# A change to a kernel

A Trainium2 kernel in raw Bass. Each change is traced through the code before it is run; then its result is given, and at the end why.

## The inputs

From the reference program:

~~~python
D_MODEL = 1024
BATCH = 1
SEQ = 256
DEPTH = 1
D_RNN = 1024
RNN_BLOCKS = 8
RNN_BLOCK_W = D_RNN // RNN_BLOCKS
CONV_W = 4
LRU_C = 8.0
N_HEADS = 8
HEAD_DIM = 128
D_ATTN = N_HEADS * HEAD_DIM
ROT_DIM = HEAD_DIM // 4
ROPE_THETA = 500000.0
DILATED_GROUPS = ((128, 1), (512, 4), (2048, 16))
NEG_INF = -1e30
IN_WIDTHS = (D_RNN, D_RNN, D_ATTN, D_ATTN, D_ATTN, D_ATTN, D_MODEL, D_MODEL)
D_IN = sum(IN_WIDTHS)
IN_SPLITS = [int(s) for s in np.cumsum(IN_WIDTHS)[:-1]]
NORM_EPS = 1e-6
DEPTH_2 = 2
PLE_DIM = 256
D_FF = 2816
EPS = 1e-6
ROPE_THETA_2 = 10000.0
RET_THETA = 10000.0
N_NORMS = 7
A_HEADS = 4
A_DK = 128
A_DV = 128
A_CHUNK = 64
B_Q_HEADS = 8
B_KV_HEADS = 2
B_HEAD_DIM = 64
B_WINDOW = 128
B_BLOCK = 128
C_HEADS = 4
C_DK = 256
C_DV = 512
C_CHUNK = 128
N_EVEN = (DEPTH_2 + 1) // 2
N_ODD = DEPTH_2 // 2
A_KW = A_HEADS * A_DK
A_VW = A_HEADS * A_DV
B_QW = B_Q_HEADS * B_HEAD_DIM
B_KW = B_KV_HEADS * B_HEAD_DIM
EVEN_IN = 2 * A_KW + 2 * A_VW + B_QW + 2 * B_KW
def setup_inputs(seed=0):
    out = dict(first_inputs(seed))
    for name, value in second_inputs(seed + 1).items():
        if name != "x":
            out[name + "_2"] = value
    return out
def setup_inputs(seed=0):
    import zlib
    import numpy as np
    out = dict(_drawn_inputs(seed))
    spreads = {}
    factors = {'g_norm': 8.0,
     'b_mod': 4.484,
     'b_gate': 27.388,
     'conv_b': 7.419,
     'b_a': 63.762,
     'b_x': 50.495,
     'hgrn_lb_2': 6.031}
    for name, (base, spread) in spreads.items():
        noise = np.random.default_rng([zlib.crc32(name.encode()), seed]).standard_normal(out[name].shape)
        drawn = base * np.exp(spread * noise) if base else spread * noise
        out[name] = __import__('jax').numpy.asarray(drawn.astype(out[name].dtype))
    for name, factor in factors.items():
        out[name] = (out[name] * factor).astype(out[name].dtype)
    return out
~~~

## The kernel

This version passes the check below. Parts that the changes do not touch are left out, as marked.

~~~python
import math
from contextlib import ExitStack
import numpy as np
import concourse.bass as bass
from concourse import mybir
from concourse.alu_op_type import AluOpType as ALU
F32 = mybir.dt.float32
F32R = mybir.dt.float32r
I32 = mybir.dt.int32
ACT = mybir.ActivationFunctionType
AX_X = mybir.AxisListType.X
P = 128
SEQ, D = 256, 1024
TOK = SEQ // P
KC = D // P
UNIT = 2048
RING = 4
BANK = 512
EPS = 1e-6
NEG = -1e30
HEADS, HD = 8, 128
ROT1 = HD // 4
CONV_W = 4
LRU_C = 8.0
FF = 2816
FF_TILES = FF // 256
FF_FIRST, FF_LAST = 2, FF_TILES - 1
FF_LOOPS = (FF_LAST - FF_FIRST) // 2 - 1
FF_CHUNKS = FF // P
PLE = 256
A_HEADS, A_CHUNK = 4, 64
B_HEADS, B_HD, B_KV = 8, 64, 2
C_HEADS, C_DK, C_DV = 4, 256, 512
FREQ1, FREQB, FREQC = ROT1 // 2, B_HD // 2, C_DK // 2
FREQS = FREQ1 + FREQB + FREQC
ROPE1 = slice(0, FREQ1)
ROPEB = slice(FREQ1, FREQ1 + FREQB)
ROPEC = slice(FREQ1 + FREQB, FREQS)
N_MOD1, N_MOD2 = 8, 4
U_IN, U_OUT = 32, 12
U_GATE = 20
U_FFN_IN, U_FFN_OUT = 2 * FF_TILES, FF_CHUNKS // 2
U_EVEN_OUT, U_EVEN, U_ODD_IN, U_ODD_OUT = 4, 17, 24, 8
U_TOTAL = U_IN + U_OUT + 4 * (U_FFN_IN + U_FFN_OUT) + U_EVEN + U_ODD_IN + U_ODD_OUT + 2 * 4
R_TOTAL = U_TOTAL + N_MOD1 + N_MOD2
def raw_of(u):
    return u + N_MOD1 + (N_MOD2 if u >= U_GATE else 0)
def loads_of(u):
    return raw_of(u) - N_MOD1
G_XZ0, G_Q, G_K, G_V, G_ZA, G_XZ1, G_GR, G_GA, G_OA, G_OR, G_WO = range(11)
SLOTS = 8 * 11
HEAD_SLOT = 38
CONV = ((11, 12, 13), (51, 52, 53))
GATE_R, GATE_I, DECAY, GATED = (17, 57), (20, 59), (20, 60), (21, 61)
RECURRENCE, KEPT, MULT, SCAN = (25, 61), (25, 65), (27, 67), (28, 67)
# ... lines 56 to 63 stand in the diff
SWA_MIXES = (15, 17, 20, 22)
ODD_Q, ODD_K, ODD_G0, ODD_G1, ODD_V0, ODD_V1, ODD_O0, ODD_O1 = range(8)
RET_TURNS, RET_MIXES = (43, 48, 52, 57), (38, 43, 48, 52)
RET_SQUARES, RET_OUT = (39, 44, 48, 53), (41, 46, 50, 55)
ODD_TURNS = {7: 0, 12: 1, 15: 0, 20: 1}
ODD_HEADS = {23: (0, 1), 25: (2, 3)}
COL, _at = {}, 0
for _name, _n in (("c", 8), ("g_norm", 8), ("b_mod", 16), ("conv_w", 32), ("conv_b", 8), ("b_a", 8),
                  ("b_x", 8), ("lam", 8), ("lb", 8)):
    COL[_name] = _at
    _at += _n
N_COLS = _at
SETUP = N_COLS + 8 + FREQS + P
def build(nc, io):
    with ExitStack() as ctx:
        def sem(name):
            return ctx.enter_context(nc.semaphore(name))
        base = [(nc.sbuf_usable_end - nc.sbuf_bytes_remaining + 31) // 32 * 32]
        def placed(name, shape, dtype, at):
            return nc.alloc_sbuf_tensor_at(name, shape, dtype, offset=at)
        def sb(name, shape, dtype=F32):
            at = base[0]
            base[0] += (4 * int(np.prod(shape[1:])) + 31) // 32 * 32
            assert base[0] <= nc.sbuf_usable_end, (name, base[0], nc.sbuf_usable_end)
            return placed(name, shape, dtype, at)
        raw = sb("raw", [P, RING, UNIT])
        whi = sb("whi", [P, RING, UNIT], F32R)
        wlo = sb("wlo", [P, RING, UNIT], F32R)
        mod_raw = placed("mod_raw", [P, N_MOD1, UNIT], F32, base[0] - 8 * RING * UNIT)
        h = sb("h", [P, TOK, D])
        xn = sb("xn", [P, TOK, D])
        feeds = sb("feeds", [P, 2, KC, SEQ], F32R)
        feed_hi, feed_lo = feeds[:, 0, :, :], feeds[:, 1, :, :]
        g_at = base[0]
        gpre = sb("gpre", [P, D])
        gpost = sb("gpost", [P, D])
        bgate = placed("bgate", [P, 2 * D], F32, g_at)
        sin_t = sb("sin_t", [P, TOK, FREQS])
        cos_t = sb("cos_t", [P, TOK, FREQS])
        c_act = sb("c_act", [P, KC])
        mod = sb("mod", [P, 16])
        scale_g = sb("scale_g", [P, KC])
        sp8 = sb("sp8", [P, KC])
        nsp8 = sb("nsp8", [P, KC])
        lb = sb("lb", [P, A_HEADS])
        om_lb = sb("om_lb", [P, A_HEADS])
        lb_m1 = sb("lb_m1", [P, A_HEADS])
        pos_f = sb("pos_f", [P, 4])
        mhalf = sb("mhalf", [P, A_HEADS])
# ... lines 113 to 128 left out
        tiny = sb("tiny", [P, 10, KC])
# ... lines 130 to 161 left out
        sz = sb("sz", [P, KC, SEQ])
        full = placed("full", [P, KC, SEQ], F32, sz_at)
# ... lines 164 to 181 left out
        ones = sb("ones", [P, P])
# ... lines 183 to 226 left out
        qcT = sb("qcT", [P, KC, SEQ])
        kcT = sb("kcT", [P, KC, SEQ])
        feed2_hi = placed("feed2_hi", [P, KC, SEQ], F32R, pool_at)
        feed2_lo = placed("feed2_lo", [P, KC, SEQ], F32R, pool_at + 4 * KC * SEQ)
# ... lines 231 to 235 left out
        acc = [ctx.enter_context(nc.psum_tensor(f"acc{t}", [P, 2 * BANK], F32)) for t in range(TOK)]
# ... lines 237 to 241 left out
        loaded = [sem(f"loaded{i}") for i in range(RING)]
# ... lines 243 to 246 left out
        hi_ready = sem("hi_ready")
# ... lines 248 to 251 left out
        mod_columns = sem("mod_columns")
        shift_part, scale_part = sem("shift_part"), sem("scale_part")
        columns_read = sem("columns_read")
# ... lines 255 to 285 left out
        gate_zeroed, gate_bias = sem("gate_zeroed"), sem("gate_bias")
        gateb_ready, gateb_moved = sem("gateb_ready"), sem("gateb_moved")
        silu_done = sem("silu_done")
        v_ready = sem("v_ready")
        ret_mixed, ret_taken = sem("ret_mixed"), sem("ret_taken")
        aux_ready, aux_read = sem("aux_ready"), sem("aux_read")
        f_sig, logs_ready, b_ready = sem("f_sig"), sem("logs_ready"), sem("b_ready")
        ea_ready, ebd_in, keys_ready = sem("ea_ready"), sem("ebd_in"), sem("keys_ready")
        sink_in, sink_exp = sem("sink_in"), sem("sink_exp")
        even_consts, swa_scored, swa_max, swa_p = sem("even_consts"), sem("swa_scored"), sem("swa_max"), sem("swa_p")
        swa_mixed, pt_ready, q_silu, hgrn_out = sem("swa_mixed"), sem("pt_ready"), sem("q_silu"), sem("hgrn_out")
        sq_ready, sqm_ready, rstdm_ready, silu_ready, gated = (
            sem("sq_ready"), sem("sqm_ready"), sem("rstdm_ready"), sem("silu_ready"), sem("gated"))
        gate_scaled, hid_made, hid_split = sem("gate_scaled"), sem("hid_made"), sem("hid_split")
        rest_copied = sem("rest_copied")
        ple_gate, ple_mul, ple_hi, ple_lo = sem("ple_gate"), sem("ple_mul"), sem("ple_hi"), sem("ple_lo")
        ple_done, ple_out = sem("ple_done"), sem("ple_out")
        def lanes(t):
            return slice(P * t, P * t + P)
        def wait_rest(engine, u, it=None):
            engine.wait_ge(lo_ready, u + 1 if it is None else it * RING + (u + 1))
        def mod_source(half, r):
            pair, part = r // 2, slice(D * (r % 2), D * (r % 2) + D)
            if half == 0:
                return mod_raw[:, pair, part]
            return mod_raw[:, RING + 2 + pair, part] if pair < 2 else mod_more[:, pair - 2, part]
        def by_kind(ap, half):
            return ap.rearrange("p (s f) -> p s f", s=2)[:, :, 4 * half:4 * half + 4]
        def mod_count(half, r):
            return half * len(MOD_DVE[0]) + MOD_DVE[half].index(r) + 1
        MODS_USED = len(MOD_DVE[0]) + len(MOD_DVE[1])
        def wait_gate_used(engine, r):
            engine.wait_ge(mod_used, MODS_USED + r + 1)
        def by_two(ap):
            return ap.rearrange("p (i n) -> p i n", i=2)
        def chunks(ap, n=4):
            return [ap[:, P * i:P * i + P] for i in range(n)]
        gates_at = []
        block = ctx.enter_context(nc.Block())
        @block.scalar
        def _(act):
            n = {"u": 0, "e": [0, 0], "first": 0, "used": 0, "tb": 0, "ss": 0, "h": 0, "ple": 0, "mix": 0, "pre": 0,
                 "scaled": 0, "made": 0}
            def hi(times=1, it=None):
                for _ in range(times):
                    u = n["u"]
                    n["u"] += 1
                    if u >= U_TOTAL:
                        return
# ... lines 335 to 341 stand in the diff
                    act.activation(whi[:, u % RING, :], raw[:, u % RING, :], ACT.Copy).then_inc(hi_ready, 1)
            def sums(t, units=RING, it=None):
                n["e"][t] += 1
                if t == 0:
                    n["first"] += 1
                    act.wait_ge(first_sums, n["first"] if it is None else it + n["first"])
                else:
                    n["used"] += units
                    act.wait_ge(unit_used, n["used"] if it is None else it * RING + n["used"])
            def mix():
                n["mix"] += 1
                act.wait_ge(mix_ready, n["mix"])
            def square_sum(src, junk):
                i = n["ss"] % 4
                n["ss"] += 1
                act.activation(junk, src, ACT.Square, accum_out=ss[:, i:i + 1]).then_inc(ss_ready, 1)
            def pre_square(t, junk):
                act.activation(junk, h[:, t, :], ACT.Square, accum_out=pre_ss[:, t:t + 1]).then_inc(pre_sums, 1)
            def pre_scale(t):
                n["pre"] += 1
                act.wait_ge(pre_rstd, n["pre"])
            def next_turn(it=None):
                b, k = n["tb"] % 2, n["tb"] // 2
                n["tb"] += 1
                act.wait_ge(turned[b], (0 if it is None else it) + (k + 1))
                return b
            def feed(dst, t, parts=2):
                for i in range(parts):
                    b = next_turn()
                    act.activation(dst[:, 4 * i:4 * i + 4, lanes(t)],
                                   turn[:, b, :].rearrange("p (c s) -> p c s", c=4), ACT.Copy).then_inc(fed_hi, 1)
            def after_h():
                n["h"] += 1
                act.wait_ge(h_ready, n["h"])
            def load_gains(dst, src, signal):
                act.dma_start(dst[:, :], src.partition_broadcast(P)).then_inc(signal, 16)
            def first_rows():
                act.wait_ge(rstd_ready, 1)
                act.activation(xn[:, 0, :], h[:, 0, :], ACT.Copy, scale=rs[:, 0:1]).then_inc(x_staged[0], 1)
            def first_feed(half, t):
                b = next_turn()
                act.wait_ge(mod_done, half + 1)
                for c in range(4):
                    f = 4 * half + c
                    act.activation(full[:, f, lanes(t)], turn[:, b, P * c:P * c + P], ACT.Identity,
                                   bias=mod[:, f:f + 1], scale=scale_g[:, f:f + 1])\
                        .then_inc(moved[b] if c == 3 else first_full, 1)
                act.wait_ge(first_full, 3 * (2 * half + t + 1))
                act.wait_ge(moved[b], half + 1)
                part = (slice(None), slice(4 * half, 4 * half + 4), lanes(t))
                act.activation(feed_hi[part], full[part], ACT.Copy).then_inc(fed_hi, 1)
            act.wait_ge(setup_loaded, 16)
            act.activation(c_act[:, :], cols[:, COL["c"]:COL["c"] + KC], ACT.Silu).then_inc(c_ready, 1)
            act.wait_ge(x_loaded[0], 16)
            square_sum(h[:, 0, :], xn[:, 0, :])
# ... lines 397 to 403 stand in the diff
            first_feed(1, 0)
            hi()
            first_feed(1, 1)
            def block1_sums(g, t):
                if g in (G_Q, G_K):
                    sums(t)
                    act.activation(xn[:, t, :], acc[t][:, :], ACT.Copy).then_inc(acc_free[t], 1)
                elif g == G_V:
                    sums(t)
                    act.activation(v1[:, t, :], acc[t][:, :], ACT.Copy).then_inc(acc_free[t], 1)
                elif g in (G_XZ0, G_XZ1):
                    sums(t)
                    act.activation(xn[:, t, 0:BANK], acc[t][:, 0:BANK], ACT.Copy).then_inc(staged_act, 1)
                    act.activation(xn[:, t, BANK:D], acc[t][:, BANK:D], ACT.Silu).then_inc(acc_free[t], 1)
                elif g == G_ZA:
                    sums(t)
                    act.activation(yat[:, t, :], acc[t][:, :], ACT.Silu).then_inc(acc_free[t], 1)
                elif g in (G_GR, G_GA):
                    sums(t)
                    act.wait_ge(acc_free[t], n["e"][t])
                    dst = sgr if g == G_GR else sga
                    act.activation(dst[:, t, :], dst[:, t, :], ACT.Sigmoid).then_inc(gates_ready, 1)
                elif g == G_OA:
                    sums(t)
                    act.wait_ge(rnn_out, 2)
                    act.activation(feed_hi[:, :, lanes(t)], sz[:, :, lanes(t)], ACT.Copy).then_inc(rnn_fed_hi, 1)
                elif g == G_OR:
                    sums(t)
                elif g == G_WO:
                    sums(t)
                    after_h()
                    square_sum(h[:, t, :], xn[:, t, :])
            def block1_turned(g, t):
                if g in (G_Q, G_K):
                    n["tb"] += 1
                    b = next_turn()
                    dst = qT if g == G_Q else kT
                    act.activation(dst[:, 4:8, lanes(t)], turn[:, b, :].rearrange("p (c s) -> p c s", c=4),
                                   ACT.Copy).then_inc(moved[b], 1)
                elif g in (G_XZ0, G_XZ1):
                    b = next_turn()
                    if g == G_XZ1 and t == 0:
                        act.wait_ge(rnn_out, 1)
                    act.activation(xr[:, :, CONV_W - 1 + P * t:CONV_W - 1 + P * t + P],
                                   turn[:, b, :].rearrange("p (c s) -> p c s", c=4), ACT.Copy).then_inc(moved[b], 1)
                    n["tb"] += 1
                    if t == TOK - 1:
                        half = 0 if g == G_XZ0 else 1
                        act.wait_ge(moved[b], n["tb"] // 2)
                        act.wait_ge(pads_ready, 1)
                        for c in range(4):
# ... lines 455 to 498 left out
            for s in range(SLOTS + 1):
                g, j = s // 8, s % 8
                if s == SLOTS:
                    hi()
                if s == HEAD_SLOT + 2 * (HEADS - 1):
                    head_exp(HEADS - 1)
                if s == 8 * (G_GA + 1):
                    hi()
# ... lines 507 to 517 left out
                if j in (5, 6, 7) or (j == 0 and 0 < s < SLOTS and g != G_GA + 1):
                    hi()
# ... lines 520 to 554 left out
            def ffn(second, layer):
# ... lines 556 to 577 left out
                def tile_hi(j, it=None):
                    n["made"] += 1
                    act.wait_ge(hid_made, n["made"] if it is None else it * 2 + n["made"])
                    at = slice(2 * j, 2 * j + 2) if it is None else bass.ds(it * 4 + 2 * j, 2)
                    act.activation(hid_hi[:, at, :], hid[:, :, 0, :], ACT.Copy).then_inc(fed_hi, 1)
                def tile_done(j, it=None):
                    hi(1, it)
                    tile_rest(1, it)
                    hi(1, it)
# ... lines 587 to 618 left out
                hi(3)
                n["tb"] += 1
                hidden(0)
                hi()
# ... lines 623 to 638 left out
                hi(3)
                if not second and layer == 0:
                    embed(0)
                hi()
                hi(3)
                for t in range(TOK):
                    sums(t, units=U_FFN_OUT)
                    square_sum(acc[t][:, :], xn[:, t, :])
                    if t == 0:
                        hi()
# ... lines 649 to 652 left out
                    if t == 0:
                        hi(3)
            def embedding(layer):
# ... lines 656 to 673 left out
                hi(2)
                if not layer:
# ... lines 676 to 679 left out
                    hi()
                    square_half(0)
                else:
                    hi()
# ... lines 684 to 693 left out
                hi()
            def mixer_end(units, junk):
                for t in range(TOK):
                    sums(t, units)
                    square_sum(acc[t][:, :], xn[:, t, :])
                    if t == 0:
                        hi()
# ... lines 701 to 703 left out
                    if t == 0:
                        hi(3)
            def even():
# ... lines 707 to 771 left out
                hi(2)
                embed(1)
                hi()
                evacuate_swa(1)
                hi()
                probs(0)
                forget_query(0)
                hi()
                probs_turned(0)
                probs(1)
                hi()
                hi()
# ... lines 784 to 786 left out
                hi()
# ... lines 788 to 798 left out
                hi()
# ... lines 800 to 807 left out
                hi(2)
# ... lines 809 to 813 left out
                hi()
# ... lines 815 to 823 left out
                hi()
                fed("h0", 0, 0)
                hi()
# ... lines 827 to 829 left out
                hi()
                feed(feed_hi, 0)
                hi()
# ... lines 833 to 836 left out
                hi()
                after_h()
                pre_square(1, ymix[:, 1, :])
            def odd():
# ... lines 841 to 866 left out
                for s in range(8 * ODD_O1 + 2):
# ... lines 868 to 875 left out
                    if s == 53:
                        hi()
# ... lines 878 to 881 left out
                    if s != 53 and g < ODD_O1 and j in (5, 6, 7) or j == 0 and g:
                        hi()
# ... lines 884 to 899 left out
        def _(sp):
# ... lines 901 to 907 left out
            sp.dma_start(raw[:, 0, :], io["units"][N_MOD1]).then_inc(loaded[0], 16)
            sp.dma_start(mod_raw[:, RING + 2, :], io["units"][4]).then_inc(mod_loaded[4], 16)
            sp.dma_start(raw[:, 1, :], io["units"][N_MOD1 + 1]).then_inc(loaded[1], 16)
# ... lines 911 to 913 left out
            for j in (2, 3):
                sp.dma_start(raw[:, j, :], io["units"][N_MOD1 + j]).then_inc(loaded[j], 16)
# ... lines 916 to 919 left out
            with sp.Fori(0, U_GATE // RING - 1) as it:
                for j in range(RING):
                    wait_rest(sp, j, it)
                    sp.dma_start(raw[:, j, :], io["units"][bass.ds(it * RING + (N_MOD1 + RING + j), 1)][0])\
                        .then_inc(loaded[j], 16)
            for j in range(N_MOD2):
                wait_rest(sp, U_GATE - RING + j)
                sp.dma_start(raw[:, j, :], io["units"][N_MOD1 + U_GATE + j]).then_inc(loaded[j], 16)
            for j in range(RING):
                wait_gate_used(sp, j)
                sp.dma_start(raw[:, j, :], io["units"][raw_of(U_GATE) + j]).then_inc(loaded[j], 16)
            with sp.Fori(0, U_TOTAL // RING - U_GATE // RING - 1) as it:
                for j in range(RING):
                    wait_rest(sp, U_GATE + j, it)
                    sp.dma_start(raw[:, j, :], io["units"][bass.ds(it * RING + (raw_of(U_GATE) + RING + j), 1)][0])\
                        .then_inc(loaded[j], 16)
            for u in range(U_TOTAL // RING * RING, U_TOTAL):
                wait_rest(sp, u - RING)
                sp.dma_start(raw[:, u % RING, :], io["units"][raw_of(u)]).then_inc(loaded[u % RING], 16)
# ... lines 939 to 946 left out
        def _(pool):
# ... lines 948 to 952 left out
            def rstd(times=1):
                for _ in range(times):
# ... lines 955 to 988 left out
            pool.memset(ones[:, :], 1.0)
# ... lines 990 to 1023 left out
        def _(dve):
# ... lines 1025 to 1032 left out
            def lo(times=1, it=None):
                for _ in range(times):
# ... lines 1035 to 1038 left out
                    dve.wait_ge(hi_ready, u + 1 if it is None else it * RING + (u + 1))
                    dve.tensor_tensor(wlo[:, u % RING, :], raw[:, u % RING, :],
                                      whi[:, u % RING, :].bitcast(F32), ALU.subtract).then_inc(lo_ready, 1)
# ... lines 1042 to 1093 left out
                    ins = dve.scalar_tensor_tensor(h[:, t, halves[half]], out[:, halves[half]], r, h[:, t, halves[half]],
                                                   ALU.mult, ALU.add)
                    if not next_norm:
                        ins.then_inc(normed, 1)
                    else:
                        if half == 0:
                            mark(ins)
                            settle()
                        else:
                            ins.then_inc(h_ready, 1)
                            n["h"] += 1
                            dve.wait_ge(h_ready, n["h"])
                        pre(t, half)
            def rotate(t, heads, half, table, a, b, width):
                x = xn[:, t, 0:heads * width].rearrange("p (a d) -> p a d", a=heads)[:, :, 0:2 * half]\
                    .rearrange("p a (i f) -> p a i f", i=2)
                cos4 = cos_t[:, t, table].rearrange("p (a i f) -> p a i f", a=1, i=1)
                sin3 = sin_t[:, t, table].rearrange("p (a f) -> p a f", a=1)
                mark(dve.tensor_tensor(a[:, :, :, :], x, cos4.to_broadcast([P, heads, 2, half]), ALU.mult))
                mark(dve.scalar_tensor_tensor(b[:, :, 0, :], x[:, :, 1, :], -1.0,
                                              sin3.to_broadcast([P, heads, half]), ALU.mult, ALU.mult))
                mark(dve.tensor_tensor(b[:, :, 1, :], x[:, :, 0, :], sin3.to_broadcast([P, heads, half]), ALU.mult))
                settle()
                dve.tensor_tensor(x, a[:, :, :, :], b[:, :, :, :], ALU.add).then_inc(staged_dve, 1)
            dve.wait_ge(setup_loaded, 16)
            lam = cols[:, COL["lam"]:COL["lam"] + KC]
            mark(dve.tensor_scalar(tiny[:, 0, :], lam, -1.0, None, ALU.mult))
            settle()
            dve.tensor_tensor(tiny[:, 1, :], tiny[:, 0, :], lam, ALU.max).then_inc(lam_abs, 1)
            dve.tensor_tensor(tiny[:, 9, 0:A_HEADS], cols[:, COL["lb"]:COL["lb"] + A_HEADS],
                              cols[:, COL["lb"] + A_HEADS:COL["lb"] + 2 * A_HEADS], ALU.subtract).then_inc(lam_abs, 1)
            n["rs"] += 1
            def mod_products(half, rows):
                dst, kinds = mod_part[:, D * half:D * half + D], ((0, BANK), (BANK, D))
                for r in rows:
                    dve.wait_ge(mod_loaded[4 * half + r // 2], 16)
                    src, c = mod_source(half, r), c_act[:, r:r + 1]
                    if r == MOD_DVE[half][0]:
                        dve.tensor_scalar(dst, src, c, None, ALU.mult).then_inc(mod_used, 1)
                    elif r < KC - 1:
                        dve.scalar_tensor_tensor(dst, src, c, dst, ALU.mult, ALU.add).then_inc(mod_used, 1)
                    else:
                        for (a, b), signal in zip(kinds, (shift_part, mod_used)):
                            dve.scalar_tensor_tensor(dst[:, a:b], src[:, a:b], c, dst[:, a:b], ALU.mult, ALU.add)\
                                .then_inc(signal, 1)
                    if r < KC - 1:
                        dve.wait_ge(mod_used, mod_count(half, r))
            def mod_begun(half):
                seen = len(MOD_PE[0]) * half
# ... lines 1143 to 1149 stand in the diff
                    if i < len(MOD_PE[half]) - 1:
                        mark(ins)
                        settle()
                    else:
                        ins.then_inc(columns_read, 1)
                dve.wait_ge(columns_read, half + 1)
            def mod_ended(half):
                dve.wait_ge(mod_summed, half + 1)
                mark(dve.tensor_tensor(by_kind(mod[:, :], half),
                                       aux[:, 1, KC * half:KC * half + KC].rearrange("p (s f) -> p s f", s=2),
                                       by_kind(mod[:, :], half), ALU.add))
                settle()
                part = slice(4 * half, 4 * half + 4)
                dve.scalar_tensor_tensor(scale_g[:, part], mod[:, KC + 4 * half:KC + 4 * half + 4], 1.0,
                                         cols[:, COL["g_norm"] + 4 * half:COL["g_norm"] + 4 * half + 4],
                                         ALU.add, ALU.mult).then_inc(mod_done, 1)
            def first_rest(half, t):
                n["tb"] += 1
                n["fed"] += 1
                dve.wait_ge(fed_hi, n["fed"])
                part = (slice(None), slice(4 * half, 4 * half + 4), lanes(t))
                dve.tensor_tensor(feed_lo[part], full[part], feed_hi[part].bitcast(F32), ALU.subtract)\
                    .then_inc(first_fed, 1)
            dve.wait_ge(c_ready, 1)
            mod_products(0, MOD_DVE[0])
            mod_begun(0)
# ... lines 1176 to 1183 stand in the diff
            mod_begun(1)
            lo()
            mod_ended(1)
            dve.wait_ge(mod_used, MODS_USED)
            lo()
            first_rest(1, 0)
            lo()
            first_rest(1, 1)
            def angles():
                mark(dve.tensor_copy(pos_f[:, :], pos_i[:, 0:4]))
                settle()
                for t in range(TOK):
                    mark(dve.tensor_scalar(ang[:, t, ROPE1], invf[:, ROPE1], pos_f[:, t:t + 1], None, ALU.mult))
                    mark(dve.tensor_scalar(ang[:, t, FREQ1:], invf[:, FREQ1:], pos_f[:, TOK + t:TOK + t + 1], None,
                                           ALU.mult))
                settle()
            def reduced(table, shift):
                two_pi, parts = 2 * math.pi, []
                rest = two_pi
                for _ in range(3):
                    scale = 2.0 ** (7 - math.floor(math.log2(rest)))
                    parts.append(math.floor(rest * scale) / scale)
                    rest -= parts[-1]
                parts.append(rest)
                big = 1.5 * 2.0 ** 23
                mark(dve.tensor_scalar(trn[:, :, :], ang[:, :, :], 1.0 / two_pi, shift, ALU.mult, ALU.add))
                settle()
                mark(dve.tensor_scalar(trn[:, :, :], trn[:, :, :], big, big, ALU.add, ALU.subtract))
                settle()
                src = ang
                for part in parts:
                    mark(dve.scalar_tensor_tensor(red[:, :, :], trn[:, :, :], -part, src[:, :, :], ALU.mult, ALU.add))
                    settle()
                    src = red
                if shift:
                    mark(dve.tensor_scalar(red[:, :, :], red[:, :, :], math.pi / 2, None, ALU.add))
                    settle()
                dve.tensor_scalar(table[:, :, :], red[:, :, :], 3.1415925, -3.1415925, ALU.min, ALU.max)\
                    .then_inc(angles_ready, 1)
            def small_columns():
                dve.wait_ge(lam_exp, 1)
                e, z, z2, q = (tiny[:, k, :] for k in (2, 5, 6, 7))
                mark(dve.tensor_scalar(z, e, 2.0, None, ALU.add))
                settle()
                mark(dve.reciprocal(z, z))
                settle()
                mark(dve.tensor_tensor(z, z, e, ALU.mult))
                settle()
                mark(dve.tensor_tensor(z2, z, z, ALU.mult))
# ... lines 1233 to 1271 left out
            def block1_sums(g, t):
# ... lines 1273 to 1278 left out
                elif g in (G_GR, G_GA):
                    sums(t)
                    dve.wait_ge(scores_ready, HEADS)
                    dst, at = (sgr, 0) if g == G_GR else (sga, D)
                    dve.tensor_tensor(dst[:, t, :], acc[t][:, :], bgate[:, at:at + D], ALU.add)\
# ... lines 1284 to 1404 left out
            for s in range(SLOTS + 1):
# ... lines 1406 to 1451 left out
                if s in MOD2_UNITS:
                    r = MOD2_UNITS.index(s)
                    dve.wait_ge(gate_bias, 16)
                    dve.wait_ge(loaded[r], 16 * (U_GATE // RING + 1))
                    for c in range(2):
                        ins = dve.scalar_tensor_tensor(gate_part[:, :], raw[:, r, D * c:D * c + D],
# ... lines 1458 to 1469 left out
            def ffn(second, layer):
# ... lines 1471 to 1502 left out
                def tile_lo(j, it=None):
                    n["fed"] += 1
                    dve.wait_ge(fed_hi, n["fed"] if it is None else it * 2 + n["fed"])
                    at = slice(2 * j, 2 * j + 2) if it is None else bass.ds(it * 4 + 2 * j, 2)
                    dve.tensor_tensor(hid_lo[:, at, :], hid[:, :, 0, :], hid_hi[:, at, :].bitcast(F32), ALU.subtract)\
# ... lines 1508 to 1860 left out
        def _(pe):
# ... lines 1862 to 1873 left out
            def wide(u, i, t, it=None):
                s, out = u % RING, acc[t][:, BANK * (i // 2):BANK * (i // 2) + BANK]
                for k in range(4):
                    c, w = 4 * (i % 2) + k, slice(BANK * k, BANK * k + BANK)
                    rounded(out, feed_hi[:, c, lanes(t)], feed_lo[:, c, lanes(t)], whi[:, s, w], c == 0)
                rest(u, t, it)
                for k in range(4):
                    c, w = 4 * (i % 2) + k, slice(BANK * k, BANK * k + BANK)
                    last = pe.matmul(out, feed_hi[:, c, lanes(t)], wlo[:, s, w], start=False, stop=c == KC - 1)
                return last
            def narrow(u, t):
                s, out = u % RING, acc[t][:, BANK:BANK + 256]
                for c in range(KC):
                    rounded(out, feed_hi[:, c, lanes(t)], feed_lo[:, c, lanes(t)], whi[:, s, 256 * c:256 * c + 256], c == 0)
                rest(u, t)
                for c in range(KC):
                    last = pe.matmul(out, feed_hi[:, c, lanes(t)], wlo[:, s, 256 * c:256 * c + 256], start=False,
                                     stop=c == KC - 1)
                return last
            def deep(u, i, t, xh, xl, chunk, first, last):
                s = u % RING
                for k in range(2):
                    for half in range(2):
                        w = slice(D * k + BANK * half, D * k + BANK * half + BANK)
                        rounded(acc[t][:, BANK * half:BANK * half + BANK], xh[:, chunk + k, lanes(t)],
                                xl[:, chunk + k, lanes(t)], whi[:, s, w], first and k == 0)
# ... lines 1900 to 1906 left out
            def unit(u, t, it=None):
                if t == 0:
                    pe.wait_ge(hi_ready, u + 1 if it is None else it * RING + (u + 1))
# ... lines 1910 to 1916 left out
                    ins.then_inc(first_sums, 1)
            def turns(parts, it=None):
                b, k = n["tb"] % 2, n["tb"] // 2
                n["tb"] += 1
                if k:
                    pe.wait_ge(moved[b], k if it is None else it + k)
                for i, part in enumerate(parts):
                    last = pe.transpose(turn[:, b, P * i:P * i + P], part, ident[:, :])
                last.then_inc(turned[b], 1)
            def all_moved(it=None):
                for use in (n["tb"] - 1, n["tb"] - 2):
                    pe.wait_ge(moved[use % 2], use // 2 + 1 if it is None else it + (use // 2 + 1))
            def feed_rows(rows, signal=None, name=None):
                if signal is not None:
                    n[name] += 1
                    pe.wait_ge(signal, n[name])
                turns(chunks(rows[:, 0:BANK]))
                turns(chunks(rows[:, BANK:D]))
            def feed_normed(rows):
                for half in (rows[:, 0:BANK], rows[:, BANK:D]):
                    n["normed"] += 1
                    pe.wait_ge(normed, n["normed"])
                    turns(chunks(half))
            def hooked(count, i, t):
                return i == (count - 2 if count == RING and t == 1 else count - 1)
            def group_wide(kinds, hooks, it=None):
                u0 = n["u"]
                n["u"] += len(kinds)
                for t in range(TOK):
                    ready(t, it)
                    for i, kind in enumerate(kinds):
                        if hooked(len(kinds), i, t):
                            hooks[t]()
                        unit(u0 + i, t, it)
                        ins = wide(u0 + i, i, t, it) if kind == "wide" else narrow(u0 + i, t)
                        ends(ins, t, i == len(kinds) - 1)
                    if t == 0 and len(kinds) and hooks[2] is not None:
                        hooks[2]()
            def group_deep(count, xh, xl, chunk, first, last, hooks):
                u0 = n["u"]
                n["u"] += count
                for t in range(TOK):
                    if first:
                        ready(t)
                    for i in range(count):
                        if hooked(count, i, t) and hooks[t] is not None:
                            hooks[t]()
                        unit(u0 + i, t)
                        ins = deep(u0 + i, i, t, xh, xl, chunk + 2 * i, first and i == 0, last and i == count - 1)
# ... lines 1966 to 1978 stand in the diff
                for f in range(KC):
                    if f == KC // 2:
                        pe.wait_ge(mod_used, mod_count(half, KC - 1))
                    at = KC * half + f
                    last = pe.matmul(aux[:, 1, at:at + 1], mod_part[:, D * half + P * f:D * half + P * f + P],
                                     ones[:, 0:1], start=True, stop=True)
                last.then_inc(mod_summed, 1)
            def first_turns(half, t):
                pe.wait_ge(x_staged[t], 1)
                turns(chunks(xn[:, t, BANK * half:BANK * half + BANK]))
            def wide_part(u, i, t, rest):
                s = u % RING
                for k in range(4):
                    c = 4 * (i % 2) + k
                    w, out = slice(BANK * k, BANK * k + BANK), acc[t][:, BANK * (i // 2):BANK * (i // 2) + BANK]
                    if rest:
                        last = pe.matmul(out, feed_hi[:, c, lanes(t)], wlo[:, s, w], start=False, stop=False)
                    else:
# ... lines 1997 to 2015 stand in the diff
            wide_part(1, 2, 0, False)
            mod_sums(1)
            wide_part(1, 2, 1, False)
            pe.wait_ge(lo_ready, 2)
            for t in range(TOK):
                ends(wide_part(1, 2, t, True), t, False)
            keys_turned = []
            def block1_turns(g, t):
                if g in (G_Q, G_K):
                    feed_rows(xn[:, t, :], staged_dve, "dve")
                    if g == G_K and t == 1:
                        keys_turned.append(n["tb"] // 2)
                elif g in (G_XZ0, G_XZ1):
                    n["act"] += 1
                    pe.wait_ge(staged_act, n["act"])
                    turns(chunks(xn[:, t, 0:BANK]))
                    pe.wait_ge(acc_free[t], g + 1)
                    turns(chunks(xn[:, t, BANK:D]))
                elif g == G_GA:
                    pe.wait_ge(mixed_read, HEADS)
                    feed_rows(yat[:, t, :])
                elif g == G_OR:
                    feed_rows(xn[:, t, :], staged_dve, "dve")
                elif g == G_WO:
                    feed_normed(xn[:, t, :])
            def gates(half, which):
                pe.wait_ge(block1_loaded, 16 * 4)
                pe.wait_ge(conv_done, half + 1)
                for pair in range(2):
                    b, k = n["tb"] % 2, n["tb"] // 2
                    n["tb"] += 1
                    pe.wait_ge(moved[b], k)
                    for c in range(2):
                        last = pe.matmul(turn[:, b, SEQ * c:SEQ * c + SEQ], w_ax[:, half, which, 2 * pair + c, :],
                                         xc[:, 2 * pair + c, :], start=True, stop=True)
                    last.then_inc(turned[b], 1)
            def head_scores(i):
                if i == 0:
                    for b in range(2):
                        pe.wait_ge(moved[b], keys_turned[0])
                else:
                    pe.wait_ge(scores_read, i)
                if i >= 2:
                    pe.wait_ge(mixed_read, i - 1)
                pe.matmul(aux[:, 0, 0:P], qT[:, i, 0:P], kT[:, i, 0:P], start=True, stop=True)
                pe.matmul(aux[:, 0, P:3 * P], qT[:, i, P:SEQ], kT[:, i, :], start=True, stop=True)\
                    .then_inc(scores_ready, 1)
            def head_turns(i):
                pe.wait_ge(probs_ready, i + 1)
# ... lines 2065 to 2082 left out
            for s in range(4, SLOTS):
# ... lines 2084 to 2099 left out
                if s == GATEB_SLOT:
                    pe.wait_ge(mixed_read, HEADS)
                    wait_gate_used(pe, N_MOD2 - 1)
                    for b in range(2):
                        last = pe.matmul(aux[:, b, :], ones[:, :], gate_part[:, BANK * b:BANK * b + BANK],
# ... lines 2105 to 2124 left out
            def ffn(second, layer):
# ... lines 2126 to 2131 left out
                def turned_unit(u, half, c, it):
                    s = u % RING
                    for b in range(2):
                        both = acc[c][:, BANK * b:BANK * b + BANK]
                        for k in range(4):
                            kc, at = 4 * half + k, BANK * k + SEQ * b + P * c
                            pe.matmul(both, whi[:, s, at:at + P], feeds[:, :, kc, :], start=kc == 0, stop=False)
                        if b == 0:
                            rest(u, c, it)
                        for k in range(4):
                            kc, at = 4 * half + k, BANK * k + SEQ * b + P * c
                            ins = pe.matmul(both[:, 0:SEQ], wlo[:, s, at:at + P], feed_hi[:, kc, :], start=False,
                                            stop=kc == KC - 1)
# ... lines 2145 to 2163 left out
                with pe.Fori(0, FF_LOOPS) as it:
                    for _ in range(2):
# ... lines 2166 to 2177 left out
            def embedding(layer):
# ... lines 2179 to 2193 left out
                if layer:
                    for half in range(2):
                        for i in range(RING):
                            s = (u0 + i) % RING
                            for k in range(2):
                                w = slice(D * k + BANK * half, D * k + BANK * half + BANK)
                                ins = three(acc[1][:, BANK * half:BANK * half + BANK], feed_hi[:, 2 * i + k, lanes(1)],
                                            feed_lo[:, 2 * i + k, lanes(1)], whi[:, s, w], wlo[:, s, w],
# ... lines 2202 to 2208 left out
            def even():
# ... lines 2210 to 2231 left out
                def swa_scores(k):
# ... lines 2233 to 2240 left out
                    for cols, q, keys in ((slice(0, P), slice(0, P), slice(0, P)),
                                          (slice(P, 3 * P), slice(P, 2 * P), slice(0, 2 * P))):
                        for j in range(2):
                            at = slice(B_HD * j, B_HD * j + B_HD)
                            last = pe.matmul(aux[:, j, cols], qbT[at, k, q], kbT[at, keys], start=False,
# ... lines 2246 to 2293 left out
                def embed(u, t):
                    s = u % RING
                    for k in range(2):
                        for half in range(2):
                            w = slice(D * k + BANK * half, D * k + BANK * half + BANK)
                            done = three(aux[:, half, :], pT_hi[0][:, k, lanes(t)], pT_lo[0][:, k, lanes(t)],
                                         whi[:, s, w], wlo[:, s, w], k == 0, k == 1)
# ... lines 2301 to 2307 left out
                swa, hgrn = ([[(kind, at + k, k, t) for k in range(2)] for t in range(TOK)]
                             for kind, at in (("out_swa", 13), ("out_hgrn", 15)))
# ... lines 2310 to 2453 left out
def constants():
# ... lines 2455 to 2460 left out
    count = ((c - s >= 0) & (c - s <= 128)).astype(np.int64)
    for r in (4, 16):
        count += (c - s >= 0) & ((c - s) % r == 0)
    bias1 = np.where(count > 0, np.log(np.maximum(count, 1)), NEG)
# ... lines 2465 to 2478 left out
def kernel(**inputs):
# ... lines 2480 to 2486 left out
    half = [slice(0, BANK), slice(BANK, D)]
# ... lines 2488 to 2498 left out
    even_kv = even_in[:, 5 * kw:].reshape(KC, P, 256).transpose(1, 0, 2).reshape(1, P, UNIT)
# ... lines 2500 to 2545 left out
~~~

## The check

Each version is built for the chip and then run in the instruction-level simulator with its race detector on. The run must end, and the outputs must be finite and agree with the reference within bounds. A version can fail by a data race, a semaphore race, a deadlock, NaN or inf, wrong values, a read of memory that it has not written, or a refusal by the build. The simulator fills memory that was never written with NaN and refuses most reads of bytes that still belong to an earlier tile.

## Change 1, to the kernel above

~~~diff
--- before.py
+++ after.py
@@ -56,8 +56,8 @@
 TABLES_SLOT, PARAMETERS_SLOT, COLUMNS_SLOT = 10, 12, 18
 MOD2_SLOT, MOD2_UNITS, GATEB_SLOT = 30, (33, 34, 35, 36), 74
 FIRST_ORDER = ((0, 0), (0, 1), (1, 0), (1, 1), (2, 0), (3, 0), (2, 1), (3, 1))
-MOD_PE = ((0, 2), (0,))
-MOD_DVE = ((1, 3, 4, 5, 6, 7), (1, 2, 3, 4, 5, 6, 7))
+MOD_PE = ((0, 2, 4), (0,))
+MOD_DVE = ((1, 3, 5, 6, 7), (1, 2, 3, 4, 5, 6, 7))
 EVEN_TURNS = ("q0 k0 q1 k1 f0 g0 p0 p4 p1 p5 f1 g1 p2 p6 p3 p7 s0 s1 h0 h1").split()
 SWA_SCORES = (11, 13, 15, 17)
 SWA_TURNS = (14, 16, 19, 21)
@@ -335,7 +335,7 @@
                     more = 0 if it is None else it
                     act.wait_ge(loaded[u % RING], more * 16 + 16 * (loads_of(u) // RING + 1))
                     if u < RING:
-                        act.wait_ge(mod_columns, min(u + 1, 2))
+                        act.wait_ge(mod_columns, min(u + 1, 3))
                         act.wait_ge(mod_used, mod_count(0, 2 * u + 1))
                     else:
                         act.wait_ge(unit_used, more * RING + (u - RING + 1))
@@ -397,7 +397,7 @@
             first_rows()
             act.wait_ge(x_loaded[1], 16)
             square_sum(h[:, 1, :], xn[:, 1, :])
-            hi()
+            n["u"] += 1
             first_feed(0, 0)
             first_feed(0, 1)
             hi(2)
@@ -1143,7 +1143,7 @@
                 dve.wait_ge(mod_columns, seen + len(MOD_PE[half]))
                 before = by_kind(cols[:, COL["b_mod"]:COL["b_mod"] + 2 * KC], half)
                 for i in range(len(MOD_PE[half])):
-                    at = 2 * KC * half + KC * i
+                    at = 4 * KC * half + KC * i
                     ins = dve.tensor_tensor(by_kind(mod[:, :], half),
                                             aux[:, 0, at:at + KC].rearrange("p (s f) -> p s f", s=2), before, ALU.add)
                     before = by_kind(mod[:, :], half)
@@ -1176,8 +1176,11 @@
             r = next_rstd()
             dve.tensor_scalar(xn[:, 1, :], h[:, 1, :], r, None, ALU.mult).then_inc(x_staged[1], 1)
             mod_ended(0)
+            dve.wait_ge(loaded[0], 16)
+            dve.wait_ge(mod_columns, 1)
+            dve.tensor_copy(whi[:, 0, :], raw[:, 0, :]).then_inc(hi_ready, 1)
+            first_rest(0, 0)
             lo()
-            first_rest(0, 0)
             mod_products(1, MOD_DVE[1][0:1])
             first_rest(0, 1)
             mod_products(1, MOD_DVE[1][1:])
@@ -1966,13 +1969,15 @@
                         ends(ins, t, last and i == count - 1)
                     if t == 0 and hooks[2] is not None:
                         hooks[2]()
-            def mod_column(half, i):
+            def mod_column(half, i, pace=0):
                 r = MOD_PE[half][i]
                 pe.wait_ge(mod_loaded[4 * half + r // 2], 16)
                 for f in range(KC):
-                    at = 2 * KC * half + KC * i + f
+                    at = 4 * KC * half + KC * i + f
                     last = pe.matmul(aux[:, 0, at:at + 1], mod_source(half, r)[:, P * f:P * f + P], c_act[:, r:r + 1],
                                      start=True, stop=True)
+                    if pace and f % pace == 1:
+                        paced(1)
                 last.then_inc(mod_columns, 1)
             def mod_sums(half):
                 pe.wait_ge(shift_part, half + 1)
@@ -1997,19 +2002,28 @@
                         pe.matmul(out, feed_hi[:, c, lanes(t)], whi[:, s, w], start=(c == 0), stop=False)
                         last = pe.matmul(out, feed_lo[:, c, lanes(t)], whi[:, s, w], start=False, stop=False)
                 return last
+            def paced(count):
+                for _ in range(count):
+                    pe.matmul(acc[1][:, BANK:BANK + P], ones[:, :], ones[:, :], start=True, stop=True)
             pe.wait_ge(pads_ready, 1)
+            paced(12)
             pe.wait_ge(c_ready, 1)
-            mod_column(0, 0)
-            mod_column(0, 1)
+            mod_column(0, 0, 2)
+            mod_column(0, 1, 2)
+            paced(4)
+            mod_column(0, 2)
             first_turns(0, 0)
+            paced(3)
             mod_sums(0)
             first_turns(0, 1)
-            pe.wait_ge(columns_read, 1)
-            mod_column(1, 0)
+            paced(8)
             for t in range(TOK):
                 pe.wait_ge(first_fed, t + 1)
                 unit(0, t)
                 ends(wide(0, 0, t), t, False)
+                if t == 0:
+                    pe.wait_ge(columns_read, 1)
+                    mod_column(1, 0)
             for t in range(TOK):
                 first_turns(1, t)
             pe.wait_ge(hi_ready, 2)
~~~

### Trace

1. The diff, in order.
 - Constants: row 4 of half 0 moves from `MOD_DVE` to `MOD_PE`.
 - Scalar `hi`: the `mod_columns` cap goes from 2 to 3.
 - Scalar prologue: `hi()` for unit 0 becomes `n["u"] += 1`.
 - Vector `mod_begun`: the `aux` column stride per half goes from `2 * KC` to `4 * KC`.
 - Vector prologue: waits on `loaded[0]` and `mod_columns`, then `tensor_copy` of `raw[:, 0, :]` to `whi[:, 0, :]` with `hi_ready` +1; `first_rest(0, 0)` now precedes `lo()`.
 - Tensor `mod_column`: same stride, plus an optional `pace`.
 - Tensor prologue: `paced` matmuls into `acc[1][:, BANK:BANK + P]`, a third column call, and `mod_column(1, 0)` moved after token tile 0 of unit 0.

2. Row bookkeeping. `MOD_DVE[0]` is (1, 3, 5, 6, 7), so `mod_count(0, 1)` = 1, `mod_count(0, 3)` = 2, `mod_count(0, 5)` = 3 and `mod_count(0, 7)` = 5. `MODS_USED` = 5 + 7 = 12. `mod_count`, `mod_begun` and `wait_gate_used` derive from these tuples. Rows 0 to 7 are all covered once. The first DVE row is still 1, so the initialising multiply is still reached.

3. Does a `whi` slot get overwritten while row data is still in it? `mod_raw` starts 64 KiB before `feeds`'s predecessors, at `8 * RING * UNIT` bytes below `base[0]`, so `mod_raw[:, 0..3]` is `whi[0..3]` and 4..7 is `wlo[0..3]`. Row 4 lies in pair 2, so in `whi[2]`. Unit 2 waits `mod_columns >= min(3, 3)`, which is row 4's column, and `mod_used >= 3`, which is row 5. Unit 1 waits 2 columns (row 2) and `mod_used >= 2` (row 3). Unit 3 waits for 5 products, rows 6 and 7 included. For unit 0 the DVE copy waits `mod_columns >= 1` for row 0. Row 1 was read by DVE itself and its completion was awaited by `dve.wait_ge(mod_used, mod_count(half, r))`. The overlap is closed.

4. `aux` columns. Half 0 writes 0-7, 8-15 and 16-23; half 1 writes 32-39. `mod_begun` reads the same `at`. Half 0 awaits `mod_columns >= 3`, half 1 awaits 3 + 1 = 4. Row 0 of half 1 is written only after `columns_read >= 1`, so PE does not enter that bank while DVE reads it. The sums use `aux[:, 1, ...]`, another bank. Closed.

5. `paced`. It writes bank 1 of `acc[1]` in fp32 from `ones`, [128,128] operands, 128 columns. Unit 0 with i = 0 writes bank 0 (`BANK * (0 // 2)`). Unit 1 with i = 2 later writes bank 1 with `start=(c == 0)`, which overwrites. All are on PE, and the Trainium skill's tensor-engine page states that matmuls complete in program order. No printed reader of that bank appears before the real data. `ones` is written by the Pool engine; the place of the `pads_ready` increment is left out, and the PE wait on it stands before the first `paced`.

6. Does the new order deadlock? PE needs `first_fed >= 1`, from `first_rest(0, 0)`, then `hi_ready >= 1`, then `lo_ready >= 1` from the `lo()` that follows. After tile 0 it does `mod_column(1, 0)`. DVE reaches `mod_begun(1)` only after `first_rest(0, 1)`, and its `mod_columns >= 4` is met by that PE call, which needs only `lo_ready`, `columns_read` and the load. No cycle.

7. `wlo[0]` is `mod_raw[:, 4]`, which `mod_source` never gives: half 0 uses indices 0-3, half 1 uses 6, 7 or `mod_more`. So `lo()` for unit 0 harms nothing. The copy's F32R output is of the same kind as the DVE-written `feed_lo`. That operand raises no objection.

8. Who increments `hi_ready`? Formerly the Scalar engine alone, in unit order, so value 1 meant unit 0. Now DVE posts unit 0 with `dve.tensor_copy(whi[:, 0, :], raw[:, 0, :]).then_inc(hi_ready, 1)`, and Scalar posts unit 1 in `hi(2)`. Question: can Scalar's unit 1 increment come before DVE's?

9. Scalar's path to unit 1: `first_feed(0, 0)` and `first_feed(0, 1)` wait on `turned`, `mod_done >= 1`, `first_full` and `moved`. Then `hi` waits `loaded[1] >= 16`, `mod_columns >= 2`, `mod_used >= 2`. `mod_done` comes from `mod_ended(0)`, the instruction before the copy. PE's two `first_turns(0, t)` wait on `x_staged`, also earlier on DVE. The remaining terms come from Scalar itself, from earlier DVE or PE work, or from the DMA into `raw[:, 1, :]`. None is released by the copy.

10. DVE's copy additionally waits `loaded[0] >= 16`, a different DMA. With the copy late, Scalar can finish both feeds and unit 1 while it is still pending. `hi_ready` is then 1 with `whi[0]` unwritten.

11. Which waits are exposed? `lo()` for unit 0 does `dve.wait_ge(hi_ready, 1)`, and `unit(0, 0)` does `pe.wait_ge(hi_ready, 1)`. DVE's can be met by either engine's increment. PE's is preceded by `first_fed >= 1`, from a DVE instruction issued behind the copy. DVE's own wait is behind the copy in issue, but the Vector page of the Trainium skill says its drain does not make a same-engine read-after-write safe, and the semaphore meant to prove the copy's completion can be satisfied by unit 1's increment. So program order does not turn this into a wait on one definite increment. The suspicion stands.

12. By typical timing the copy, 2048 fp32 elements, ends before Scalar's two feeds do, so values would probably come out right. Waits for 2 and above need both increments and are unaffected.

13. Weighing: rows, columns, aliasing, PSUM banks and progress close. The open place is `hi_ready` with two unordered incrementing engines and DVE's wait for value 1, in `lo()`, that either can meet. That ambiguity is in the code whatever the timing, so the forecast is a semaphore race, with some chance that the first_fed path and in-order queue satisfy the detector.

Verdict before the run: it fails with a semaphore race (chance of passing: 30 in 100).

### Result

The version failed with a semaphore race.

~~~text
SemaphoreRace: Activation (I-204) increments semaphore 114:hi_ready from 1 to 2 and is not ordered after DVE (I-2116)'s wait for it >= 1, which can be met by DVE (I-2112) (incremented it to 1) and also by this update: on hardware the wait may pass after either.
~~~

## Trying a fix

Steps 8 to 11 found it: I-204 is Scalar's unit 1 increment, I-2112 the DVE copy's, I-2116 the wait in `lo()` for unit 0. Scalar must see `hi_ready >= 1` before unit 1; one wait before `hi(2)` also covers PE's `unit(0, 0)`.

~~~diff
--- before.py
+++ after.py
@@ -401,4 +401,5 @@
             first_feed(0, 0)
             first_feed(0, 1)
+            act.wait_ge(hi_ready, 1)
             hi(2)
             first_feed(1, 0)
~~~

Before the first Scalar increment only the DVE copy can meet the new wait, so every Scalar increment follows the one that the waits for 1 counted. The copy needs `loaded[0]`, row 0's column and `mod_ended(0)`, none of which needs unit 1, so no cycle appears. Counts stay the same. The remaining risk is a second fault hidden by this one, in the moved rows or in left-out lines; it looks small. Chance of passing: 88 in 100.

The patched version passed the check.

The run bears the cause out: with the one wait added, the race is gone and no second fault shows; the patched version was not run on a chip. The patch cures the fault. It gives up one overlap: Scalar can no longer round unit 1 while Vector's copy is still pending. A separate semaphore for the copy, awaited in `lo()` and `unit(0, 0)`, would keep that overlap, provided that every later wait on `hi_ready` counts one less.

## Why change 1 failed

An increment that a wait did not count is safe when ordered after that wait or after the increments it counted; the message applies this rule. Before the change Scalar alone raised `hi_ready`, in unit order.

Chip harm is unclear. The Vector page reports that one intervening Vector op removed the stale read; `first_rest(0, 0)` stands between the copy and `lo()`, and `unit(0, 0)` comes after `first_fed`.

The trace in hindsight. Steps 8 to 11 decided it, and their finding holds.

Step 12 is too quick in "Waits for 2 and above need both increments": the count alone does not show it. In the failing version `hi(2)` posts units 1 and 2, and unit 2 waits only for `loaded[2]`, three columns and `mod_used` 3, so Scalar alone could bring the count to 2. The patched version closes this as well, since both posts come after the new wait.

Its timing claim, that the copy ends before Scalar's two feeds, was a guess. The message's 1 to 2 fits it for that run only.

Step 9 is wrong in a detail: "also earlier on DVE" holds for `x_staged[1]` only, since `x_staged[0]` is raised by Scalar itself in `first_rows()`; its conclusion stands.

Step 11 leaves out the Vector op of `first_rest(0, 0)` between copy and subtract, which weakens the stale-read argument but not the race. The result settles step 13's doubt: in-order queues did not satisfy the detector.

To carry over. When one unit's increment of a counting semaphore moves to another engine, check that the next units' increments are ordered after that increment, or after each wait that it is to meet, since otherwise low counts no longer say which unit is ready. A wait on the engine that posts the next units is one way to get that order.
